# A change to a kernel

A Trainium2 kernel in Tile. Each change is traced through the code before it is run; then its result is given, and at the end why.

## The inputs

From the reference program:

~~~python
D_MODEL = 1024
BATCH = 1
SEQ = 1024
DEPTH = 1
HEAD_DIM = 64
A_HEADS = 8
A_WIDTH = A_HEADS * HEAD_DIM
B_HEADS = 8
B_WIDTH = B_HEADS * HEAD_DIM
B_KV = 2
B_HPG = B_HEADS // B_KV
KV_W = B_KV * HEAD_DIM
N_GATES = B_HEADS * 3
CHUNK = 128
L_CMP = 32
STRIDE_CMP = 16
CMP_HIDDEN = 256
L_SEL = 64
N_SEL = 16
WIN = 512
Q_BLOCK = 128
ROPE_THETA = 10000.0
N_GROUPS = 4
EXPERTS_PER_GROUP = 4
N_EXPERTS = N_GROUPS * EXPERTS_PER_GROUP
TOP_K_IN_GROUP = 2
D_FF_EXPERT = 512
D_PLE = 256
EPS = 1e-6
NEG = -1e30
FORCE = 1e6
OFF_Q = 2 * A_WIDTH
OFF_KV = OFF_Q + B_WIDTH
OFF_GATE = OFF_KV + 6 * KV_W
D_IN = OFF_GATE + N_GATES
kernel_name = 'hymba_gmlp_nsa_hiermoe_ple'
_drawn_inputs = setup_inputs
def setup_inputs(seed: int = 0) -> dict:
    key = jax.random.key(seed)
    ks = jax.random.split(key, 26)
    f = jnp.float32
    nrm = lambda k, shape, s: jax.random.normal(k, shape, f) * s
    gain = lambda k, shape: 1.0 + 0.02 * jax.random.normal(k, shape, f)
    return {
        'x': nrm(ks[0], (BATCH, SEQ, D_MODEL), 1.0),
        'p': nrm(ks[1], (DEPTH, BATCH, SEQ, D_PLE), 1.0),
        'norm_mix': gain(ks[2], (DEPTH, D_MODEL)),
        'w_in': nrm(ks[3], (DEPTH, D_MODEL, D_IN), D_MODEL ** -0.5),
        'gmlp_v_norm': gain(ks[4], (DEPTH, A_WIDTH)),
        'gmlp_w_s': nrm(ks[5], (DEPTH, A_HEADS, CHUNK, CHUNK), CHUNK ** -0.5),
        'gmlp_b_s': gain(ks[6], (DEPTH, A_HEADS, CHUNK)),
        'cmp_pe_k': nrm(ks[7], (DEPTH, L_CMP, HEAD_DIM), 0.02),
        'cmp_w1_k': nrm(ks[8], (DEPTH, L_CMP * HEAD_DIM, CMP_HIDDEN), (L_CMP * HEAD_DIM) ** -0.5),
        'cmp_w2_k': nrm(ks[9], (DEPTH, CMP_HIDDEN, HEAD_DIM), CMP_HIDDEN ** -0.5),
        'cmp_pe_v': nrm(ks[10], (DEPTH, L_CMP, HEAD_DIM), 0.02),
        'cmp_w1_v': nrm(ks[11], (DEPTH, L_CMP * HEAD_DIM, CMP_HIDDEN), (L_CMP * HEAD_DIM) ** -0.5),
        'cmp_w2_v': nrm(ks[12], (DEPTH, CMP_HIDDEN, HEAD_DIM), CMP_HIDDEN ** -0.5),
        'out_norm_a': gain(ks[13], (DEPTH, A_WIDTH)),
        'out_norm_b': gain(ks[14], (DEPTH, B_WIDTH)),
        'w_o': nrm(ks[15], (DEPTH, A_WIDTH + B_WIDTH, D_MODEL), (A_WIDTH + B_WIDTH) ** -0.5),
        'norm_moe': gain(ks[16], (DEPTH, D_MODEL)),
        'router_group': nrm(ks[17], (DEPTH, D_MODEL, N_GROUPS), D_MODEL ** -0.5),
        'router_expert': nrm(ks[18], (DEPTH, D_MODEL, N_EXPERTS), D_MODEL ** -0.5),
        'moe_w_gate': nrm(ks[19], (DEPTH, N_EXPERTS, D_MODEL, D_FF_EXPERT), D_MODEL ** -0.5),
        'moe_w_up': nrm(ks[20], (DEPTH, N_EXPERTS, D_MODEL, D_FF_EXPERT), D_MODEL ** -0.5),
        'moe_w_down': nrm(ks[21], (DEPTH, N_EXPERTS, D_FF_EXPERT, D_MODEL), D_FF_EXPERT ** -0.5),
        'norm_ple': gain(ks[22], (DEPTH, D_MODEL)),
        'w_ple_proj': nrm(ks[23], (DEPTH, D_PLE, D_MODEL), D_PLE ** -0.5),
        'w_ple_gate': nrm(ks[24], (DEPTH, D_MODEL, D_MODEL), D_MODEL ** -0.5),
        'norm_final': gain(ks[25], (D_MODEL,)),
    }
def setup_inputs(seed=0):
    import zlib
    import numpy as np
    out = dict(_drawn_inputs(seed))
    spreads = {}
    factors = {'gmlp_v_norm': 5.92,
     'gmlp_b_s': 3.832,
     'cmp_pe_k': 8.0,
     'out_norm_a': 4.072,
     'out_norm_b': 4.504,
     'norm_moe': 3.557,
     'norm_ple': 8.0,
     'norm_final': 2.81}
    for name, (base, spread) in spreads.items():
        noise = np.random.default_rng([zlib.crc32(name.encode()), seed]).standard_normal(out[name].shape)
        drawn = base * np.exp(spread * noise) if base else spread * noise
        out[name] = __import__('jax').numpy.asarray(drawn.astype(out[name].dtype))
    for name, factor in factors.items():
        out[name] = (out[name] * factor).astype(out[name].dtype)
    return out
~~~

## The kernel

This version passes the check below. Parts that the changes do not touch are left out, as marked.

~~~python
import math
from contextlib import ExitStack
import numpy as np
import concourse.bass as bass
import concourse.tile as tile
from concourse import mybir
F32 = mybir.dt.float32
F32R = mybir.dt.float32r
BF = mybir.dt.bfloat16
F16 = mybir.dt.float16
I32 = mybir.dt.int32
AF = mybir.ActivationFunctionType
OP = mybir.AluOpType
AX = mybir.AxisListType
PSUM = bass.MemoryType.PSUM
DRAM = bass.MemoryType.DRAM
T = 1024
# ... lines 18 to 23 left out
NF, NQ, NP2, SMALL, MID = 15, 2, 2, 32, 64
NS = NQ + NP2
NU = 4 * NQ + 2 * NP2
NB = NS + 31
# ... lines 28 to 38 left out
class Slots:
    def __init__(self, **kinds):
        self.kinds, self.n = {}, {}
        for name, where in kinds.items():
            self.add(name, where)
    def add(self, name, where):
        self.kinds[name] = [(p, b) for p, b in where for _ in range(b)]
        self.n[name] = 0
    def tile(self, shape, dt, name, tag=None):
        tag = tag or name
        kinds = self.kinds[tag]
        pool, bufs = kinds[self.n[tag] % len(kinds)]
        self.n[tag] += 1
        return pool.tile(shape, dt, name=name, tag=tag, bufs=bufs)
class K:
# ... lines 54 to 92 left out
    def rope(self, dst, z, tt, n):
        nc, sb = self.nc, self.sb
        c2 = self.cos[:, tt:tt + 1, :].to_broadcast([128, n, 64])
        t1 = sb.tile([128, 8, 64], F32, name="rp1")
        t2 = sb.tile([128, 8, 64], F32, name="rp2")
        nc.gpsimd.tensor_tensor(t1[:, :n], z, c2, op=OP.mult)
        for a, b in ((0, 32), (32, 0)):
            s2 = self.sin[:, tt:tt + 1, a:a + 32].to_broadcast([128, n, 32])
            nc.gpsimd.tensor_tensor(t2[:, :n, a:a + 32], z[:, :, b:b + 32], s2, op=OP.mult)
        nc.vector.tensor_add(dst, t1[:, :n], t2[:, :n])
    def load_w(self, ch, more=None):
# ... lines 104 to 106 left out
        for cc in range(8):
            if more and cc == 2:
                more()
            w = self.sb.tile([128, 512], F32, name="wraw")
# ... lines 111 to 115 left out
            W.append((wh, wl))
        return W
    def load_x(self, t2, *bs):
        if bs[0] == 0:
            self.x.append([self.sb.tile([128, 8, 256], F32R, name="x" + n, tag="xs" if t2 < 3 else "xt") for n in "hl"])
        xh, xl = self.x[t2]
        for b in bs:
            s = slice(4 * b, 4 * b + 4)
            xr = self.sb.tile([128, 4, 256], F32, name="xr", tag=("vh", "vl")[b])
            self.nc.sync.dma_start(xr, self.A["xT"][t2, :, s])
            self.split(xh[:, s], xl[:, s], xr)
    def norm_x(self, tt):
        nc = self.nc
        xn = self.sb.tile([128, T], F32, name="xn", tag=("wsh", "wsl")[tt % 2])
        nc.sync.dma_start(xn, self.A["x"][0, tt * 128:(tt + 1) * 128, :])
        jk = self.sb.tile([128, T], BF, name="jk")
        r = self.r1[:, :, tt]
# ... lines 133 to 136 left out
    def evac_z(self, name, tt, p):
        nc, sb = self.nc, self.sb
        r = self.r1[:, 0, tt:tt + 1]
        rows = slice(tt * 128, (tt + 1) * 128)
        if name == "u":
            for f in self.evac_u(tt, p):
                f()
            return
        t = sb.tile([128, 512], F32, name="ev")
        if name == "v":
# ... lines 147 to 152 left out
            if tt % 4 == 0:
                self.vh = sb.tile([128, 4, 512], F32R, name="vh")
                self.vl = sb.tile([128, 4, 512], F32R, name="vl")
            self.split(self.vh[:, tt % 4], self.vl[:, tt % 4], t)
            return
        if name == "q":
            nc.scalar.activation(t, p, AF.Identity, scale=self.r1[:, 1, tt:tt + 1])
            qr = sb.tile([128, 8, 64], F32, name="qr")
            self.rope(qr, t.rearrange("p (h d) -> p h d", d=64), tt, 8)
            nc.sync.dma_start(self.q_scr[rows].rearrange("p (h d) -> p h d", d=64), qr)
# ... lines 163 to 165 left out
        if name == "kv1":
            kc = sb.tile([128, 2, 64], F32, name="kc")
            self.rope(kc, t[:, 0:128].rearrange("p (h d) -> p h d", d=64), tt, 2)
            for g in range(2):
                nc.sync.dma_start(self.kc_scr[g, rows], kc[:, g])
                nc.sync.dma_start(self.vc_scr[g, rows], t[:, 128 + g * 64:192 + g * 64])
            ko, j = 256, 0
        else:
            ko, j = 0, 1
            e = sb.tile([128, 24], F32, name="eg")
            nc.scalar.activation(e, p[:, 256:280], AF.Exp, scale=self.r1[:, 2, tt:tt + 1])
            nc.vector.tensor_scalar(e, e, 1.0, None, op0=OP.add)
            nc.vector.reciprocal(self.gates[:, tt], e)
        kr = sb.tile([128, 2, 64], F32, name="kr")
        self.rope(kr, t[:, ko:ko + 128].rearrange("p (h d) -> p h d", d=64), tt, 2)
# ... lines 181 to 184 left out
            nc.tensor.transpose(kp[:, g], ks[:, g].rearrange("p a d -> p (a d)"), self.idr)
        nc.scalar.activation(self.kT[:, j, :, rows], raw(kp), AF.Copy)
        vv = t[:, ko + 128:ko + 256].rearrange("p (g d) -> p g d", g=2)
        self.split(self.V[:, j, tt, :, 0:64], self.V[:, j, tt, :, 64:128], vv)
    def evac_u(self, tt, p):
        nc, sb = self.nc, self.sb
        rows = slice(tt * 128, (tt + 1) * 128)
        X = []
        def one():
            X.append(sb.tile([128, 512], F32, name="ev"))
            nc.scalar.activation(X[0], p, AF.Gelu_apprx_tanh if tt < 4 else AF.Identity, scale=self.r1[:, 0, tt:tt + 1])
        def load():
            X.append(sb.tile([128, 512], F32, name="M", tag=("M", "wraw")[tt % 2]))
            nc.sync.dma_start(X[1], self.m_scr[rows])
        def two():
            if tt < 4:
                nc.vector.tensor_tensor(X[0], X[0], X[1], op=OP.mult)
                return
            x, e = X[0], sb.tile([128, 512], F32, name="e", tag="jk")
            nc.gpsimd.tensor_tensor(e, x, x, op=OP.mult)
            nc.vector.scalar_tensor_tensor(e, e, 1 / 0.044715, x, op0=OP.add, op1=OP.mult)
            nc.scalar.activation(e, e, AF.Tanh, scale=math.sqrt(2 / math.pi) * 0.044715)
            nc.gpsimd.tensor_tensor(x, x, X[1], op=OP.mult)
            nc.vector.scalar_tensor_tensor(x, e, 1.0, x, op0=OP.add, op1=OP.mult)
        def three():
# ... lines 210 to 213 left out
            (nc.gpsimd if tt >= 4 else nc.sync).dma_start(self.oa_scr[rows], t)
        return one, load, two, three
    def z_prod(self, W, tts, pt, n):
        for cc in range(8):
            for tt, p in zip(tts, pt):
                a, b = (x[:, cc, tt % 2 * 128:tt % 2 * 128 + 128] for x in self.x[tt // 2])
                for j, (x, w) in enumerate(((a, W[cc][0]), (a, W[cc][1]), (b, W[cc][0]))):
                    self.nc.tensor.matmul(p[:, :n], x, w, start=(cc == 0 and j == 0), stop=(cc == 7 and j == 2))
                    yield
    def z_chunk(self, ch, pairs=range(4)):
# ... lines 224 to 227 left out
        for t2 in pairs:
            if first:
                if t2 == 0:
# ... lines 231 to 238 left out
            tts = (2 * t2, 2 * t2 + 1)
            pt = [self.ps.tile([128, 512], F32, name="z") for _ in tts]
            for _ in self.z_prod(W, tts, pt, ch[2]):
                pass
            if first and t2 < 2:
                for b in range(2):
                    self.load_x(t2 + 2, b)
                    self.norm_x(2 * t2 + 4 + b)
            for tt, p in zip(tts, pt):
                self.evac_z(ch[0], tt, p)
            if ch[0] == "v" and t2 % 2:
                self.gmlp(t2 // 2)
        return W
    def extras(self):
        nc, A, sb = self.nc, self.A, self.sb
# ... lines 254 to 266 left out
    def gmlp(self, hf):
        nc, sb, ps = self.nc, self.sb, self.ps
        for hp in range(4):
# ... lines 270 to 272 left out
            for k in range(2):
                h = 2 * hp + k
                s = slice(h * 64, (h + 1) * 64)
# ... lines 276 to 281 left out
            nc.gpsimd.dma_start(self.m_scr[hf * 512:(hf + 1) * 512, hp * 128:(hp + 1) * 128].rearrange("(t p) c -> p t c", p=128),
                              mt.rearrange("p t k d -> p t (k d)"))
    def compress(self):
        nc, A, sb, ps = self.nc, self.A, self.sb, self.ps
        for kind, scr in (("k", self.kc_scr), ("v", self.vc_scr)):
            acc = ps.tile([128, 512], F32, name="acc", tag="gm")
            for q in range(4):
                if q % 2 == 0:
                    fl = sb.tile([128, T], F32, name="fl", tag="x4")
                    nc.gpsimd.dma_start(fl, A["pe_" + kind][:, q * 512:q * 512 + T].to_broadcast([128, T]))
                    for g in range(2):
                        src = scr[g]
                        nc.gpsimd.dma_start(fl[g * 64:g * 64 + 63], bass.AP(
# ... lines 295 to 298 left out
                for k in range(4):
                    c = 4 * (q % 2) + k
                    nc.tensor.transpose(tp[:, k], fl[:, c * 128:(c + 1) * 128], self.idf)
# ... lines 302 to 305 left out
            hh = sb.tile([128, 512], F32, name="hid", tag="M")
# ... lines 307 to 323 left out
            else:
                nc.vector.memset(raw(self.Vc), 0.0)
                for g in range(2):
                    s = slice(g * 64, (g + 1) * 64)
                    self.split(self.Vc[s, g, 0:64], self.Vc[s, g, 64:128], o[s, :64])
    def later(self, k, *fs):
        for n, f in enumerate(fs):
            self.dq.append((self.now + k + n, f))
# ... lines 332 to 336 left out
    def tick(self):
        self.now += 1
        self.run_later()
        while self.pq:
            self.pq.pop(0)()
    def attention(self, blocks, done, work, count):
        nc, sb, ps, sm = self.nc, self.sb, self.ps, self.small
        V, AC, G, PE = nc.vector, nc.scalar, nc.gpsimd, nc.tensor
        units, chunks, first = [], [], {}
        for i in blocks:
            first[i] = len(chunks)
            for g in range(2):
                for j in range(2):
# ... lines 350 to 354 left out
                    units.append(u)
# ... lines 356 to 358 left out
        for u, k in chunks:
            start.append(start[-1] + u["cs"][k][1])
        used = [[-1] * n for n in (10, 4, 4)]
        place, before = [], []
        for c, (u, k) in enumerate(chunks):
# ... lines 364 to 366 left out
            place.append((t, o * 512))
            before.append(b)
# ... lines 369 to 372 left out
        for c, (u, k) in enumerate(chunks):
            hp = max(1, 4 // u["cs"][k][1]) if u["cs"][k][1] < 3 else 1
            u["banks"] = u.get("banks", []) + [len(banks) + n for n in range(4 // hp)]
            banks += [(c, h, hp) for h in range(0, 4, hp)]
        for b, (c, _, _) in enumerate(banks):
# ... lines 378 to 380 left out
            due.append(u0 - (7 if n == 2 else 5) - (u["banks"][-1] - b))
        for b in range(len(banks) - 2, -1, -1):
            due[b] = min(due[b], due[b + 1])
        qT, pc, ob, O, S_ = {}, {}, {}, [None], []
        def bank(reader=None):
            if len(S_) > 1 and S_[-2]:
                S_[-2]()
            S_.append(reader)
            return ps.tile([128, 512], F32, name="S", tag="S" if "S" in ps.kinds else "gm")
        def prep(i):
            qs = []
            for g in range(2):
                q = sb.tile([128, 4, 64], F32, name="q")
                nc.sync.dma_start(q, self.q_scr[i * 128:(i + 1) * 128, g * 256:(g + 1) * 256].rearrange("p (h d) -> p h d", d=64))
                qs.append((q, sb.tile([128, 4, 3, 64], F32R, name="qs")))
            yield
            for q, s in qs:
                AC.activation(s[:, :, 0::2], q.unsqueeze(2).to_broadcast([128, 4, 2, 64]), AF.Copy)
                V.tensor_sub(s[:, :, 1], q, raw(s[:, :, 0]))
                yield
            for g in range(2):
                t = sb.tile([128, 4, 2, 128], F32R, name="qT")
                for b in range(2):
                    tp = ps.tile([128, 4, 128], F32R, name="tp")
                    for k in range(4):
                        h, a = divmod(b * 4 + k, 2)
                        PE.transpose(tp[:, k], qs[g][1][:, h, a:a + 2].rearrange("p a d -> p (a d)"), self.idr)
                    AC.activation(t[:, 2 * b:2 * b + 2].rearrange("p h a t -> p (h a) t"), raw(tp), AF.Copy)
                    if b == 1:
                        qT[i, g] = t
                    yield
            S = bank()
            PE.matmul(S, self.idb, self.mc[:, i:i + 1, :].to_broadcast([128, 8, 64]), start=True, stop=False)
            for h in range(8):
                for a in range(2):
                    g = h // 4
                    PE.matmul(S[:, h * 64:(h + 1) * 64], qT[i, g][:, h % 4, a], self.kcT[:, g * 64:(g + 1) * 64],
                              start=False, stop=(h == 7 and a == 1))
            Sv = S.rearrange("p (h n) -> p h n", h=8)
# ... lines 420 to 425 left out
            yield
            AC.activation(Pc, Pc, AF.Exp)
            yield
# ... lines 429 to 436 left out
            yield
            tp = ps.tile([128, 4, 128], F32, name="tp")
            for h in range(4):
                PE.transpose(tp[:, h], Pc[:, h].rearrange("p g n -> p (g n)"), self.idf)
# ... lines 441 to 444 left out
            yield
        STEPS = (-24, -22, -21, -18, -17, -14, -13, -11, -10, -9, -6)
        preps = {i: prep(i) for i in blocks}
        at = {i: 0 for i in blocks}
# ... lines 449 to 465 left out
        def score():
            c, h0, hp = banks[state["bank"]]
# ... lines 468 to 470 left out
            while (i, g) not in qT:
# ... lines 472 to 474 left out
            w = kn * 128
            if h0 == 0:
                t, o = place[c]
                u["P"].append(self.P[t][:, o:o + 4 * w].rearrange("p (h k) -> p h k", h=4))
                if k == 0:
                    u["nm"] = sm.tile([128, 4, n], F32, name="nm")
                    u["l"] = sm.tile([128, 4, n], F32, name="l")
            S = bank(lambda: exps())[:, :hp * w].rearrange("p (h k) -> p h k", h=hp)
            dm, wm = k0 + kn == i + 1, j == 1 and i >= 4 and k == 0
            kk = self.kT[:, j, g, k0 * 128:k0 * 128 + w]
            for x in range(hp):
                for a in range(2):
                    PE.matmul(S[:, x], qT[i, g][:, h0 + x, a], kk, start=(x + a == 0), stop=(x == hp - 1 and a == 1 and not (dm or wm)))
            if wm:
                PE.matmul(S[:, :, 0:128], self.idb, self.mb[:, 1:2].to_broadcast([128, hp, 128]), start=False, stop=not dm)
            if dm:
                PE.matmul(S[:, :, w - 128:w], self.idb, self.mb[:, 0:1].to_broadcast([128, hp, 128]), start=False, stop=True)
            V.tensor_reduce(u["nm"][:, h0:h0 + hp, k], S, axis=AX.X, op=OP.max, negate=True)
            ran = []
            def exps():
                if ran:
                    return
                ran.append(1)
                for x in range(hp):
                    h = h0 + x
                    AC.activation(u["P"][k][:, h], S[:, x], AF.Exp, bias=u["nm"][:, h, k:k + 1], accum_out=u["l"][:, h, k:k + 1])
# ... lines 501 to 504 left out
        def may_score(b, now):
            u = chunks[banks[b][0]][0]
            return (u["i"], u["g"]) in qT or now
        def stats(u):
# ... lines 509 to 512 left out
            def scale():
                for k, (_, kn) in enumerate(u["cs"]):
# ... lines 515 to 536 left out
        def ensure(u):
            while state["bank"] <= u["banks"][-1]:
                score()
            while not u["done"]:
                d = min(range(len(self.dq)), key=lambda q: self.dq[q][0])
                self.dq.pop(d)[1]()
        def trans(s):
            c, u, k, kb = slots[s]
            ensure(u)
            tp = ps.tile([128, 4, 128], F32, name="tp")
            for h in range(4):
                anchor[0] = PE.transpose(tp[:, h], u["P"][k][:, h, kb * 128:(kb + 1) * 128], self.idf)
            if kb == u["cs"][k][1] - 1:
                state["transposed"] = c + 1
            ph = sb.tile([128, 512], F32R, name="ph")
            pl = sb.tile([128, 512], F32R, name="pl")
            v = tp.rearrange("p h q -> p (h q)")
            AC.activation(ph, v, AF.Copy)
            parts[s] = ph, pl
            return lambda: V.tensor_sub(pl, v, raw(ph))
        parts, anchor = {}, [None]
        def mult(s):
            c, u, k, kb = slots[s]
            i, g, j = u["i"], u["g"], u["j"]
            if j == 0 and k == 0 and kb == 0:
# ... lines 562 to 564 left out
                PE.matmul(O[0], self.Vc[:, g], pc[i][0], start=True, stop=False)
                PE.matmul(O[0], self.Vc[:, g], pc[i][1], start=False, stop=False)
            ph, pl = parts.pop(s)
# ... lines 568 to 570 left out
            PE.matmul(O[0], v, ph, start=False, stop=False)
            PE.matmul(O[0], v, pl, start=False, stop=last)
            if last:
                def copy(o=O[0]):
                    oe = sb.tile([128, 4, 128], F32, name="oe")
                    AC.activation(oe, o.rearrange("p (h q) -> p h q", h=4), AF.Copy)
                    if s + 1 < len(slots):
                        self.later(1, lambda: self.pq.append(lambda: out(i, g, oe)))
# ... lines 579 to 583 left out
        def out(i, g, oe):
# ... lines 585 to 587 left out
            for h in range(4):
                PE.transpose(tp[:, h], oe[:, h], self.idf)
            V.tensor_reduce(ob[i][:, g * 256:(g + 1) * 256].rearrange("p (h d) -> p h d", h=4),
                            tp.rearrange("p h (a d) -> p h d a", a=2), axis=AX.X, op=OP.add)
            if g == 1:
                done(i, ob.pop(i))
        while at[blocks[0]] < len(STEPS):
            step(blocks[0])
        yield
        while due[state["bank"]] <= 0:
            score()
        while self.dq:
            self.dq.pop(0)[1]()
        trans(0)()
        yield
        for s in range(len(slots)):
            self.now = s
            lo = trans(s + 1) if s + 1 < len(slots) else None
# ... lines 606 to 608 left out
            for _ in range(min(2, len(self.pq))):
                self.pq.pop(0)()
            for _ in range(2 - bool(self.pq)):
# ... lines 612 to 615 left out
            left = max(count[0] / (len(slots) - s), 0 if self.late else 7)
# ... lines 617 to 630 left out
        yield
        out(*evac)
    def load_wo(self, c, pool, tag=None):
        w = pool.tile([128, 2, T], F32R, name="wo", tag=tag) if tag else pool.tile([128, 2, T], F32R, name=f"wo{c}")
        self.wo[c] = [w[:, 0], w[:, 1]]
        for n in range(2):
            s = slice(n * 512, (n + 1) * 512)
            if c < 4:
                w = self.sb.tile([128, 512], F32, name="wraw")
            else:
                w = self.late.tile([128, T], F32, name=("hT", "hg")[n], bufs=1)[:, :512]
            self.nc.sync.dma_start(w, self.A["w_o"][0, c * 128:(c + 1) * 128, s])
            hi, lo = (x[:, s] for x in self.wo[c])
            g = self.par[:, P_OA + c:P_OA + c + 1]
            self.nc.gpsimd.tensor_scalar(hi, w, g, 1.0, op0=OP.mult, op1=OP.mult)
            self.nc.vector.scalar_tensor_tensor(lo, w, g, raw(hi), op0=OP.mult, op1=OP.subtract)
    def trans4(self, src, tag):
        tp = self.ps.tile([128, 4, 128], F32, name="tp4", tag=tag)
        for k in range(4):
            self.nc.tensor.transpose(tp[:, k], src[:, k * 128:(k + 1) * 128], self.idf)
        return tp
    def half(self, o):
        th = self.late.tile([128, 4, 128], F32R, name="th", bufs=2)
        tl = self.late.tile([128, 4, 128], F32R, name="tl", bufs=2)
        self.split(th, tl, self.trans4(o, "tp"))
        return th, tl
    def prod(self, p, tt, b, n, first, last):
        s = slice(n * 512, (n + 1) * 512)
        for k in range(4):
            xh, xl, (wh, wl) = tt[0][:, k], tt[1][:, k], self.wo[4 * b + k]
            for a, (x, w) in enumerate(((xh, wh), (xh, wl), (xl, wh))):
                self.nc.tensor.matmul(p, x, w[:, s], start=first and k + a == 0, stop=last and k == 3 and a == 2)
                yield 1
    def work(self, W, blocks):
        nc, ps = self.nc, self.ps
        V, AC, G = nc.vector, nc.scalar, nc.gpsimd
        for t2 in range(2, 4):
            ev = []
            for tt in (2 * t2, 2 * t2 + 1):
                p = ps.tile([128, 512], F32, name="u", tag="fl")
                for _ in self.z_prod(W, (tt,), (p,), 512):
                    yield 1
                ev.append(self.evac_u(tt, p))
            (a, b, c, d), (e, f, g, h) = ev
            for k in (a, e, b, c, f, d, g, h):
                k()
            if t2 < 3:
                for c in range(2 * t2 - 2, 2 * t2):
                    self.load_wo(c, self.sb, "xs")
        late = self.open_late()
        next(late)
        sb = self.late
        M = {i: {"rows": slice(i * 128, (i + 1) * 128)} for i in blocks}
        self.mix = M
        def load_oa(X):
            X["oa"] = sb.tile([128, 512], F32, name="oa", bufs=2)
            nc.sync.dma_start(X["oa"], self.oa_scr[X["rows"]])
        def load_h(X):
            X["h1"] = sb.tile([128, T], F32, name="h1", bufs=1)
            nc.sync.dma_start(X["h1"], self.A["x"][0, X["rows"]])
        def trans(X, o):
            X["t" + o] = self.half(X[o])
        def add(X, n, p):
            s = slice(n * 512, (n + 1) * 512)
            if n == 0:
                X["hg"] = sb.tile([128, T + 1], F32, name="hg", bufs=1)
                X["hT"] = sb.tile([128, 8, 128], F32, name="hT", bufs=1)
            V.tensor_add(X["h1"][:, s], p, X["h1"][:, s])
            G.tensor_tensor(X["hg"][:, s], X["h1"][:, s], self.gmoe[:, s], op=OP.mult)
            if n:
                nc.sync.dma_start(self.h1_scr[X["rows"]], X["h1"])
        def trans_h(X, n):
            AC.activation(X["hT"][:, 4 * n:4 * n + 4], self.trans4(X["h1"][:, n * 512:(n + 1) * 512], "tp"), AF.Copy)
            if n:
                AC.activation(sb.tile([128, T], BF, name="jk", tag="oa", bufs=2), X["h1"], AF.Square, accum_out=X["sq"][:, 0:1])
                self.rstd(X["hg"][:, T:T + 1], X["sq"][:, 0:1], 1024)
                nc.sync.dma_start(self.hg_scr[X["rows"]], X["hg"])
        def rest(X, nxt):
            trans_h(X, 1)
            load_h(nxt)
            self.logits(X["i"], X["hT"], X["hg"][:, T:T + 1])
        for i, X in M.items():
            X["i"] = i
        X = M[blocks[0]]
        load_oa(X)
        for _ in late:
            pass
        load_h(X)
        trans(X, "oa")
        for n, i in enumerate(blocks[:-1]):
            X, N = M[i], M[blocks[n + 1]]
            X["sq"] = self.small.tile([128, 4], F32, name="sq")
            for t in range(NS + NF + n, NB, len(blocks) - 1):
                nc.sync.dma_start(self.y_scr[t * 128:(t + 1) * 128].rearrange("p (a n) -> p a n", a=2),
                                  X["oa"].unsqueeze(1).to_broadcast([128, 2, 512]))
            load_oa(N)
            while not i in self.ready:
                yield None
            X["ob"] = self.ready[i]
            trans(X, "ob")
            p = [None, None]
            for k in range(2):
                p[k] = ps.tile([128, 512], F32, name="wo", tag="fl")
                yield from self.prod(p[k], X["toa"], 0, k, True, False)
            trans(N, "oa")
            for k in range(2):
                yield from self.prod(p[k], X["tob"], 1, k, False, True)
                add(X, k, p[k])
                if k == 0:
                    trans_h(X, 0)
                else:
                    rest(X, N)
        X = M[blocks[-1]]
        for k in range(2):
            s = slice(k * 512, (k + 1) * 512)
            p = ps.tile([128, 512], F32, name="wo", tag="fl")
            yield from self.prod(p, X["toa"], 0, k, True, True)
            V.tensor_add(X["h1"][:, s], p, X["h1"][:, s])
# ... lines 749 to 763 left out
    def logits(self, i, hT, scale):
        nc = self.nc
        r = self.ps.tile([128, 512], F32, name="ro", tag="tp")
        for c in range(8):
            nc.tensor.matmul(r[:, :20], hT[:, c], self.rt[:, c], start=(c == 0), stop=(c == 7))
        nc.vector.tensor_scalar(self.L[:, i], r[:, :20], scale, None, op0=OP.mult)
    def ple_load(self):
        self.pT, self.pw = [], []
        for c in range(2):
            for d, v, tag in ((self.pT, self.A["pT"], "pc"), (self.pw, self.A["w_ple_proj"][0], "qs")):
                for s in (slice(0, T),) if c == 0 else (slice(0, 512), slice(512, T)):
                    w = self.sb.tile([128, s.stop - s.start], F32, name="wr", tag=tag if c else "qT")
                    self.nc.sync.dma_start(w, v[c * 128:(c + 1) * 128, s])
                    d += [w] if c else [w[:, 0:512], w[:, 512:T]]
    def filler(self):
        nc, ps = self.nc, self.ps
        for q in range(NP, 2 * NT):
            i, n = divmod(q, 2)
            rows, s = slice(i * 128, (i + 1) * 128), slice(n * 512, (n + 1) * 512)
            pe = ps.tile([128, 512], F32, name="pe", tag="S")
            for c in range(2):
                x = self.pT[2 * c + i // 4][:, i % 4 * 128:i % 4 * 128 + 128]
                nc.tensor.matmul(pe, x, self.pw[2 * c + n], start=(c == 0), stop=(c == 1))
                for _ in range(4):
                    yield
            o = self.spare[:, 1536 + q % 7 * 512:2048 + q % 7 * 512]
            nc.scalar.activation(o, pe, AF.Copy)
            nc.scalar.dma_start(self.pe_scr[rows, s], o)
    def tail(self, att, moe, work, i):
        tc, nc, ps, sb = self.tc, self.nc, self.ps, self.late
        V, AC, G = nc.vector, nc.scalar, nc.gpsimd
        F = self.filler()
        def fill(n=1000):
            for _ in range(n):
# ... lines 798 to 809 left out
        for _ in range(6):
# ... lines 811 to 813 left out
        X = self.mix[i]
        rows, h1 = X["rows"], X["h1"]
        sq = self.small.tile([128, 4], F32, name="sq")
        hg = sb.tile([128, T + 1], F32, name="hg", bufs=1)
        ob = self.ob
        tt = self.half(ob)
# ... lines 820 to 822 left out
        hT = sb.tile([128, 8, 128], F32, name="hT", bufs=1)
        for n in range(2):
            s = slice(n * 512, (n + 1) * 512)
            p = ps.tile([128, 512], F32, name="wo", tag=("O", "tp")[n])
            for k, _ in enumerate(self.prod(p, tt, 1, n, True, True)):
                if n and k == 6:
                    AC.activation(hT[:, 0:4], self.trans4(h1, "tp"), AF.Copy)
            V.scalar_tensor_tensor(h1[:, s], p, sq[:, 1:2], h1[:, s], op0=OP.mult, op1=OP.add)
            G.tensor_tensor(hg[:, s], h1[:, s], self.gmoe[:, s], op=OP.mult)
            if n == 0:
                AC.activation(sb.tile([128, 512], BF, name="jk", tag="oa", bufs=2), h1[:, s], AF.Square, accum_out=sq[:, 2:3])
        self.wp.close()
        rs = self.right.enter_context(tc.tile_pool(name="rsb", bufs=1, reuse_waits="tile", side="right"))
# ... lines 836 to 838 left out
        AC.activation(hT[:, 4:8], self.trans4(h1[:, 512:], "tp"), AF.Copy)
        AC.activation(sb.tile([128, 512], BF, name="jk", tag="oa", bufs=2), h1[:, 512:], AF.Square, accum_out=sq[:, 3:4])
        G.tensor_tensor(sq[:, 2:3], sq[:, 2:3], sq[:, 3:4], op=OP.add)
        self.rstd(hg[:, T:T + 1], sq[:, 2:3], 1024)
        nc.sync.dma_start(self.hg_scr[rows], hg)
        nc.sync.dma_start(self.h1_scr[rows], h1)
# ... lines 845 to 847 left out
        self.early = self.right.enter_context(tc.tile_pool(name="early", bufs=1, reuse_waits="tile", side="right"))
# ... lines 849 to 853 left out
    def mixer(self):
        tc, nc, A = self.tc, self.nc, self.A
        with ExitStack() as st:
            enter = st.enter_context
            def make(name, **k):
                return tc.tile_pool(name=name, bufs=1, reuse_waits="tile", **k)
# ... lines 860 to 873 left out
            with make("pz", space=PSUM, side="right") as pz:
# ... lines 875 to 879 left out
                def add(p, **k):
                    for name, b in k.items():
                        self.sb.add(name, [(p, b)])
                add(zr, ev=2, jk=1, sv=4, M=1, wraw=2, w8=4)
                add(zv, vh=1, vl=1, wsh=1, wsl=1, qr=3, gv=1)
                with make("zl") as zl:
                    add(zl, x4=3, cs=1, rp1=1, rp2=1, ks=2, kr=2, kc=2, eg=2)
                    self.sb.add("wraw", [(zr, 2), (zl, 2)])
# ... lines 888 to 896 left out
                self.sb.add("wraw", [(zr, 2)])
                cm, sm = pool("cm"), pool("sm")
                add(cm, q=2, qs=2, qT=2, Pc=1, pc=2)
                self.small = Slots(**{k: [(sm, 4)] for k in ("nm", "l", "f", "f0", "nmc", "lc", "sq")})
                self.wo, self.wo_todo, self.wo_open = {}, [], []
                self.ready, self.late = {}, None
# ... lines 903 to 920 left out
                self.ps.add("S", [(pS, 2)])
                with tc.high_priority(offset=-100000):
                    W += self.z_chunk(Z_CHUNKS[4], range(2))
                self.P = [self.sb.tile([128, 5120], F32, name="P")]
                self.P += [self.sb.tile([128, 2048], F32, name="P", tag="xs") for _ in range(2)]
                next(att)
            pl = pool("pl", space=PSUM)
            self.ps.add("O", [(pl, 1)])
            self.ps.add("fl", [(pl, 2)])
            with tc.high_priority(offset=-100000):
                for c in range(2 * 2 - 2):
                    self.load_wo(c, self.sb, "xs")
            def open_late():
                zr_st.close()
                self.late = la_st.enter_context(make("late"))
                self.wp = ExitStack()
                wp = self.wp.enter_context(make("wp", side="right"))
                yield
                for c in range(4, 6):
                    self.load_wo(c, self.sb, "xt")
                for c in range(6, 8):
                    self.load_wo(c, wp)
                self.gmoe = wp.tile([128, T], F32, name="gmoe")
                nc.sync.dma_start(self.gmoe, A["norm_moe"].to_broadcast([128, T]))
                self.rt = self.late.tile([128, 8, 20], F32, name="rt")
                nc.sync.dma_start(self.rt, A["router"])
                g = self.par[:, P_MOE:P_MOE + 8].unsqueeze(2).to_broadcast([128, 8, 20])
                nc.vector.tensor_tensor(self.rt, self.rt, g, op=OP.mult)
                yield
            self.open_late = open_late
            next(att)
            self.manual.enter_context(tc.manual_schedule())
            m = self.moe()
            self.tail(att, m, work, blocks[-1])
        for _ in m:
            pass
    def route(self, sb):
        nc, A, ps = self.nc, self.A, self.ps
        V, G = nc.vector, nc.gpsimd
# ... lines 960 to 966 left out
        self.idx, self.ea = t([NB], I32), t([A_END], I32)
        cc = t([D_N - D_E])
        nc.scalar.dma_start(cc, A["consts2"][:, D_E:D_N])
        ee, t31, t128, ids = (cc[:, a - D_E:a - D_E + n] for a, n in ((D_E, 16), (D_T31, NB), (D_T128, NB), (D_ID, 16)))
# ... lines 971 to 987 left out
        yield
# ... lines 989 to 1001 left out
        yield 12
# ... lines 1003 to 1015 left out
        yield 10
# ... lines 1017 to 1019 left out
        V.tensor_copy(self.idx[:, NS:NS + 1], p0[:, 0:1])
        yield 0
# ... lines 1022 to 1025 left out
        nb, key, start, end, base, d32, cnt = (t([16]) for _ in range(7))
        few, at = t([2, 16]), t([2, 16])
        B, Bi = t([16, NB], F16), t([16, NB], F16)
# ... lines 1029 to 1034 left out
        V.tensor_reduce(at, m2, axis=AX.X, op=OP.add)
# ... lines 1036 to 1051 left out
        def experts(a, b):
            n = b - a
            tt = t31[:, a:b].unsqueeze(2).to_broadcast([128, n, 16])
            c1, c3 = (q.rearrange("p e n -> p (e n)")[:, 0:n * 16].rearrange("p (n e) -> p n e", n=n) for q in (B, Bi))
            V.tensor_tensor(c1, bc(start, 1, [n, 16]), tt, op=OP.is_le)
            V.tensor_tensor(c3, bc(end, 1, [n, 16]), tt, op=OP.is_gt)
# ... lines 1058 to 1068 left out
        def rest(oh, tp):
# ... lines 1070 to 1075 left out
            V.tensor_scalar(base, start, 128.0, 128.0 * NS, op0=OP.mult, op1=OP.add)
# ... lines 1077 to 1089 left out
            yield
            for k in range(16):
                V.tensor_scalar(oh[:, k], iota[:, 0], lf[:, k:k + 1], None, op0=OP.is_equal)
            yield
            V.tensor_tensor(B, bc(b128, 2, [16, NB]), bc(t128, 1, [16, NB]), op=OP.is_equal)
            V.tensor_tensor(Bi, B, bc(ids, 2, [16, NB]), op=OP.mult)
            yield
            for k in range(16):
                nc.tensor.matmul(tp[:, 0:NB], oh[:, k], Bi[:, k], start=(k == 0), stop=(k == 15))
            V.tensor_copy(self.idx, tp[:, 0:NB])
            yield
            V.tensor_copy(self.slot.rearrange("p k t -> p (k t)"), sf)
            experts(3, 31)
            yield
# ... lines 1104 to 1112 left out
            yield
# ... lines 1114 to 1133 left out
    def moe_start(self):
        steps = [(0, k) for k in range(12)] + [(1, k) for k in range(8)]
        for b in range(1, NF):
            down, up = [(b, k) for k in range(8, 12)], [(b + 1, k) for k in range(4, 8) if b + 1 < NF]
            steps += [(b + 1, k) for k in range(4) if b + 1 < NF]
            steps += down + up
        self.blocks = [self.new(NS + a) for a in range(NF)]
# ... lines 1141 to 1151 left out
    def dst(self, tl, k):
        return tl.rearrange("p (j n) -> p j n", j=4 if k < 4 else 2)
    def load_next_b(self):
        eng, A = self.nc.sync, self.A
        tl = self.sb.tile([128, 2048], F32, name="rb", tag="xs")
        if self.loads_b:
            k = self.loads_b.pop(0)
            eng.dma_start(self.dst(tl, k), self.src(0, k))
            self.blocks[0]["raw"][k] = tl
        elif len(self.late_p) == 2:
            q = len(self.wpg)
            self.wpg.append(tl)
            v = A["w_ple_gate"][0, q * 256:(q + 1) * 256]
            eng.dma_start(tl.rearrange("p (c n) -> p c n", c=2), v.rearrange("(c p) n -> p c n", p=128))
        else:
            v = A["w_ple_proj"][0]
            if not self.late_p:
                tl, v = tl[:, :1024], A["pT"][:, 0:512]
            tl = tl.rearrange("p (c n) -> p c n", c=2)
            self.late_p.append(tl)
            eng.dma_start(tl, v.rearrange("(c p) n -> p c n", p=128))
    def moe(self):
        tc, nc, A = self.tc, self.nc, self.A
        V, AC, G, PE = nc.vector, nc.scalar, nc.gpsimd, nc.tensor
        blocks, steps, src, dst = self.blocks, self.steps, self.src, self.dst
        with ExitStack() as st:
# ... lines 1178 to 1194 left out
            def x_trans(B, b):
                few = B["t"] < NS or B is blocks[0]
                if b == 0:
                    B["r"] = sb.tile([128, 1], F32, name="mr", bufs=3)
# ... lines 1199 to 1201 left out
                    else:
                        B["xh"] = sb.tile([128, 8, 128], F32R, name="mxh", bufs=2)
# ... lines 1204 to 1227 left out
            def place(B, k):
                few = B["t"] < NS
                if k < 8 and k % 4 == 0:
                    B["p"].append(ps.tile([128, 512], F32, name="gu", tag="q" if few else "GU"[k // 4]))
# ... lines 1232 to 1255 left out
            def load_q(B, k):
                B["w"][k] = []
                for u in range(4 if B["t"] < NQ else 2):
# ... lines 1259 to 1261 left out
                    if u % 2 == 0:
                        tl = self.sb.tile([128, 2048], F32, name="rq", tag="xs")
# ... lines 1264 to 1358 left out
            sb = enter(tc.tile_pool(name="msb", bufs=1, reuse_waits="tile"))
            mp = enter(tc.tile_pool(name="mps", bufs=1, reuse_waits="tile", space=PSUM))
# ... lines 1361 to 1431 left out
    def ple(self):
        nc, A = self.nc, self.A
        V, AC, G, PE = nc.vector, nc.scalar, nc.gpsimd, nc.tensor
        with ExitStack() as st:
            one = st.enter_context(self.tc.tile_pool(name="pone", bufs=1, reuse_waits="tile"))
            mp = st.enter_context(self.tc.tile_pool(name="pps", bufs=1, reuse_waits="tile", space=PSUM))
            ps = Slots(pe=[(mp, 4)], tp=[(mp, 2)], pg=[(mp, 2)])
            sb = Slots(**{k: [(one, n)] for k, n in dict(h=4, pe=2, yg=4, gt=2, th=2, tl=2, sq=3).items()})
            tiles = [{"rows": slice(i * 128, (i + 1) * 128)} for i in range(NT)]
# ... lines 1441 to 1462 left out
            def trans(X):
                X["tp"] = []
                for b in range(2):
                    tp = ps.tile([128, 4, 128], F32, name="tp")
                    for k in range(4):
                        c = b * 4 + k
                        PE.transpose(tp[:, k], X["h"][:, c * 128:(c + 1) * 128], self.idf)
                    X["tp"].append(tp)
            def parts(X):
                th = X["th"] = sb.tile([128, 8, 128], F32R, name="th")
                tl = X["tl"] = sb.tile([128, 8, 128], F32R, name="tl")
# ... lines 1474 to 1524 left out
            late = []
# ... lines 1526 to 1585 left out
    def build(self):
        tc, nc = self.tc, self.nc
        with ExitStack() as st:
            dr = st.enter_context(tc.tile_pool(name="dram", bufs=1, reuse_waits="tile", space=DRAM))
            cp = st.enter_context(tc.tile_pool(name="cp", bufs=1, reuse_waits="tile"))
# ... lines 1591 to 1595 left out
            self.oa_scr = dr.tile([T, 512], F32, name="oa_scr")
# ... lines 1597 to 1611 left out
def make_rope():
    f = np.float32
    half = 32
# ... lines 1615 to 1671 left out
~~~

## The check

Each version is built for the chip and then run in the instruction-level simulator with its race detector on. The run must end, and the outputs must be finite and agree with the reference within bounds. A version can fail by a data race, a semaphore race, a deadlock, NaN or inf, wrong values, a read of memory that it has not written, or a refusal by the build. The simulator fills memory that was never written with NaN and refuses most reads of bytes that still belong to an earlier tile. Tile gives a tile its slot at its first write; tiles of one tag take their slots in the order in which the code first writes them, while other ready work may be reordered; a deadlock over slots is found when the kernel is built.

## Change 1, to the kernel above

~~~diff
--- before.py
+++ after.py
@@ -484,7 +484,8 @@
             kk = self.kT[:, j, g, k0 * 128:k0 * 128 + w]
             for x in range(hp):
                 for a in range(2):
-                    PE.matmul(S[:, x], qT[i, g][:, h0 + x, a], kk, start=(x + a == 0), stop=(x == hp - 1 and a == 1 and not (dm or wm)))
+                    for r in (slice(0, 64), slice(64, 128)):
+                        PE.matmul(S[:, x], qT[i, g][r, h0 + x, a], kk[r], start=(x + a == 0 and r.start == 0), stop=(x == hp - 1 and a == 1 and r.start == 64 and not (dm or wm)))
             if wm:
                 PE.matmul(S[:, :, 0:128], self.idb, self.mb[:, 1:2].to_broadcast([128, hp, 128]), start=False, stop=not dm)
             if dm:
~~~

### Trace

1. The diff has one hunk, inside `score()`. The contraction `PE.matmul(S[:, x], qT[i, g][:, h0 + x, a], kk, ...)` over 128 partitions becomes two matmuls, over partitions 0:64 and 64:128. Both write the same `S[:, x]`. The `start` flag gains `r.start == 0` and `stop` gains `r.start == 64`. No pool tag, tile, shape or semaphore changes. The places touched are the `S` bank, the operands `qT` and `kT`, and the PE instruction count.

2. Operand shapes. `qT[i, g]` comes from `t = sb.tile([128, 4, 2, 128], F32R, name="qT")`, so `[r, h0 + x, a]` is [64, 128]. `kk = self.kT[:, j, g, k0 * 128:k0 * 128 + w]` is two-dimensional, so `kk[r]` is [64, w]. Both operands start at the same partition, 0 or 64, which are allowed row-tile starts. The output still has 128 partitions and w columns, at most 512. Nothing here invites a refusal.

3. Does splitting the contraction change the sum? The `qs` transposes take `qs[g][1][:, h, a:a + 2]`, so with a=0 the two 64-row halves of `qT` hold slots 0 and 1, and with a=1 slots 1 and 2. `kT` is transposed from `"p a d -> p (a d)"`, also two halves of 64. A contraction over 128 rows is the sum of those over rows 0–63 and 64–127, so the intended value is unchanged except for fp32 rounding order.

4. Are those bytes written? `qT[i, g] = t` is set only once both transposed groups have been copied to all 128 partitions of `t`. The `kT` copy is `nc.scalar.activation(self.kT[:, j, :, rows], raw(kp), AF.Copy)`, again over all partitions. The new slices lie within what the old full-height operands read, so no unwritten byte enters.

5. Accumulation flags by hand, for kn=1: w=128, hp=4.
   - x=0, a=0, r=0:64: `start` is true; the bank's bits clear and columns 0–127 are overwritten.
   - x=0, a=0, r=64:128: `start` is false; it should add. The two a=1 matmuls should add likewise.
   - x=2, a=0, r=0:64: bits in columns 256–383 are clear, so it overwrites; the next three add.
   - x=3, a=1, r=64:128: `stop` is true unless a mask matmul follows.
   With kn=4, hp=1 there are four matmuls into 512 columns, `start` on the first. Only one `start` occurs per bank, so no partial sum loses its bits. The flags hold provided the writes land one after another.

6. Does that proviso hold? The row position of a matmul follows from where its operands start in SBUF, as the Trainium skill's TensorE page states. Here K=64 at partition 0 occupies rows 0–63 and K=64 at partition 64 occupies rows 64–127. These are two different row tiles with distinct row groups, and that page says matmuls in distinct row groups run concurrently, starting about 4 ns apart. Completion in program order does not separate their streams: each emits w columns (128 to 512) while the other is emitting.

7. Where do the concurrent streams land? Both have `S[:, x]` as destination: same bank, all four quadrants, the very same columns. The PSUM page of the Trainium skill says different row tiles may not access one bank at the same time, that software must synchronise them, and that measured cases raise `PSUM_COLLISION` from four columns upward. Here w is at least 128.

8. Does anything order the pair? Tile derives dependencies from accesses, but for two TensorE instructions it supplies queue order only, with no semaphore wait. Between the r=0:64 and r=64:128 matmuls in the inner loop stands no other instruction, no other engine and no wait. `bank()` allocates a single `S` tile for the whole group, so the two row tiles do not have separate banks. The transition from r=64:128 with a=0 to r=0:64 with a=1 has the same shape. The conflict therefore arises in the first `score()` call and in every later one.

9. Neighbours. The mask matmuls `PE.matmul(S[:, :, 0:128], self.idb, ...)` use a full-height contraction, so they share row groups with the preceding half. The reader `V.tensor_reduce(u["nm"]...` is ordered behind the writes to `S` by tracked dependencies. No slot order changes, and extra PE instructions create no new wait, so no deadlock appears.

10. Weighing: operands, flags and arithmetic are sound, and numerically the version would match if the writes were serial. The fault is two row tiles writing one PSUM bank with nothing but queue order between them, present from the first score bank on. The remaining doubt is whether the check's detector reports row-tile overlap. The forecast is that it reports an unordered PSUM bank conflict.

Verdict before the run: it fails with a data race (chance of passing: 22 in 100).

### Result

The version failed with a data race.

~~~text
PsumBankConflict: PSUM bank conflict (core 0): PE WRITE(S_2275) and the earlier PE WRITE(S_2275) both use PSUM bank 3, partitions 0-31, and nothing orders them: the earlier instruction is PE instruction #1022 and engine PE is only synchronized with PE instructions through #1016. PSUM collision: two Tensor Engine matmuls from different row tiles (stationary operands at SBUF partitions 0 and 64, tiling mode 64x128) write the same PSUM bank quadrant (partitions 0-127 and 0-127) without ordering. The PE array runs different row tiles of one tiling mode concurrently; on trn2 this is NRT error 1004 (PSUM_COLLISION) at 4 or more fp32 columns per matmul and silently wrong sums at 1-2 columns.
Prior Instruction I-2276 :  PE Matmult wait:S[DVE_49]>=204 out=[dt.float32@S_2275_set:[[512, 128], [1, 256]]] in=[dt.float32r@kT_89_set:[[4096, 64], [1, 256]], dt.float32r@qT_1604_set:[[1024, 64], [1, 128]]] start_tensor_calc=True stop_tensor_calc=False tile_size=(64, 128) tile_position=(0, 0) 
Current Instruction I-2277 :  PE Matmult out=[dt.float32@S_2275_set:[[512, 128], [1, 256]]] in=[dt.float32r@kT_89_set+262144:[[4096, 64], [1, 256]], dt.float32r@qT_1604_set+65536:[[1024, 64], [1, 128]]] start_tensor_calc=False stop_tensor_calc=False tile_size=(64, 128) tile_position=(64, 0) 
~~~

## Trying a fix

Steps 6 to 8 found it: I-2276 and I-2277 are the `r` halves of one `S[:, x]`, 256 columns, at tile_position (0, 0) and (64, 0). A repair that keeps both halves in one bank needs a wait or an explicit drain between them; grouping each bank by half leaves one crossing, which a Vector read of `S` orders.

~~~diff
--- before.py
+++ after.py
@@ -485,6 +485,9 @@
             for x in range(hp):
                 for a in range(2):
-                    for r in (slice(0, 64), slice(64, 128)):
-                        PE.matmul(S[:, x], qT[i, g][r, h0 + x, a], kk[r], start=(x + a == 0 and r.start == 0), stop=(x == hp - 1 and a == 1 and r.start == 64 and not (dm or wm)))
+                    PE.matmul(S[:, x], qT[i, g][0:64, h0 + x, a], kk[0:64], start=(x + a == 0), stop=False)
+            V.tensor_reduce(u["nm"][:, h0:h0 + hp, k], S, axis=AX.X, op=OP.max, negate=True)
+            for x in range(hp):
+                for a in range(2):
+                    PE.matmul(S[:, x], qT[i, g][64:128, h0 + x, a], kk[64:128], start=False, stop=(x == hp - 1 and a == 1 and not (dm or wm)))
             if wm:
                 PE.matmul(S[:, :, 0:128], self.idb, self.mb[:, 1:2].to_broadcast([128, hp, 128]), start=False, stop=not dm)
~~~

The added reduction waits for every lower-half write of the bank, and the upper half's writes wait for that read, so the row tiles are ordered. Its maximum is overwritten by the existing reduction before `exps()` uses `nm`. One `start` still precedes all adds. No slot or space is added. The main risks are a refusal of the read before `stop`, and the switch to the full-height mask matmuls, which still rests on queue order. A pass is likely. Chance of passing: 77 in 100.

The patched version stopped with an error in the simulator.

~~~text
RuntimeError: Attempt to read from psum tensor S_2275 but that data is in the middle of an accumulation group. 
~~~

### A second try, on top of the first

The run shows that the row-tile conflict on `S_2275` is not what stopped it; the first patch brought a fault of its own. All its lower-half matmuls carry `stop=False`, since the only true `stop` comes with the last upper-half matmul or a mask. The added `V.tensor_reduce` therefore reads `S` inside an open group, which the simulator refuses. The ordering is still needed, but it must not pass through the bank. Both halves read different partitions of the same `qT[i, g][:, h0:h0 + hp]`. A Vector copy of that slice onto itself, over all 128 partitions, must wait for every lower-half matmul, which read rows 0:64. Every upper-half matmul must wait for the copy, because it reads rows 64:128 that the copy writes. The group stays open and nobody reads `S` early.

~~~diff
--- before.py
+++ after.py
@@ -486,5 +486,5 @@
                 for a in range(2):
                     PE.matmul(S[:, x], qT[i, g][0:64, h0 + x, a], kk[0:64], start=(x + a == 0), stop=False)
-            V.tensor_reduce(u["nm"][:, h0:h0 + hp, k], S, axis=AX.X, op=OP.max, negate=True)
+            V.tensor_copy(qT[i, g][:, h0:h0 + hp], raw(qT[i, g][:, h0:h0 + hp]))
             for x in range(hp):
                 for a in range(2):
~~~

The copy gives a path from Tensor to Vector and back: it overwrites what the lower half read and produces what the upper half reads. Input and output addresses coincide, and the values are already in F32R, so rounding again should change nothing. Slots and space stay as they were. Doubt remains over `raw` on this four-dimensional slice and over the mask matmuls, full height after 64-row ones, which rest on queue order. A pass is more likely than not. Chance of passing: 77 in 100.

The patched version passed the check.

The pass confirms that a path through `qT` orders the two row tiles and that the sums still agree, also with the full-height mask matmuls after the halves; the patched version was not run on a chip. The patch cures the fault and keeps both 64-row halves. It gives up their overlap within a bank and adds a Vector copy per bank. A separate PSUM bank for each half, summed afterwards, would be another place to mend.

## Why change 1 failed

The rule that decides stands in the Trainium skill's PSUM page: matmuls of different row tiles may not write one bank × quadrant at the same time, and software must order them. Queue order does not, for two of one tiling mode. Before the change each matmul contracted all 128 partitions and took every row group, so no second row tile existed.

The first try met a second rule: the simulator refuses a read of PSUM whose accumulation group has had no `stop`. The same page says that the hardware allows a synchronised read there.

The conflict is one of the chip too: the page measured error 1004 at four or more fp32 columns per matmul. This kernel on a chip: not run.

The trace in hindsight. Steps 6 to 8 decided it, and they hold. Recounted, step 5 holds as well: kn=1 gives hp=4 and w=128, with four matmuls per x and one `start` per bank; kn=4 gives hp=1 and four matmuls. The reported pair is the kn=2 case, which lies between those two.

The result settles step 10's doubt whether the detector reports overlapping row tiles. Step 8's claim about the first `score()` call is likely, as the message shows the first pair of a bank without naming the call. The patched version ran to the end with the contraction still split, which bears out the sum in step 3. It met no deadlock either, though the copy adds waits in both directions for each bank that step 9 did not weigh.

To carry over. When a contraction is split over partition ranges, check whether the pieces start at different row positions and write the same PSUM bank and quadrant with only queue order between them. Correct `start` flags and queue order do not make that safe for pieces of one tiling mode.
